# A change to a kernel

A Trainium2 kernel in raw Bass. Each change is traced through the code before it is run; then its result is given, and at the end why.

## The inputs

From the reference program:

~~~python
D_MODEL = 1024
BATCH = 1
SEQ = 256
DEPTH = 2
GRID_W = 64
CTX_LEN = 256
HEAD_DIM = 64
ROPE_THETA = 10000.0
NORM_EPS = 1e-6
NEG_INF = -1e30
SWA_HEADS = 8
SWA_KV_HEADS = 2
WINDOW = 128
BLOCK = 128
RWKV_HEADS = 8
RWKV_WIDTH = RWKV_HEADS * HEAD_DIM
DECAY_LORA = 64
AAA_LORA = 64
GATE_LORA = 128
RWKV_GN_EPS = 64e-5
DIFF_HEADS = 4
DIFF_V_DIM = 2 * HEAD_DIM
DIFF_SUBLN_EPS = 1e-5
N_BRANCHES = 3
D_FF = 2816
N_EXPERTS = 8
TOP_K = 2
D_FF_EXPERT = 3584
MOE_BLOCK = 128
N_DENSE = (DEPTH + 1) // 2
N_MOE = DEPTH // 2
SWA_Q = SWA_HEADS * HEAD_DIM
SWA_KV = SWA_KV_HEADS * HEAD_DIM
RWKV_SPLITS = (RWKV_WIDTH, RWKV_WIDTH, RWKV_WIDTH, DECAY_LORA, DECAY_LORA, AAA_LORA, AAA_LORA, GATE_LORA)
RWKV_COLS = 3 * RWKV_WIDTH + 2 * DECAY_LORA + 2 * AAA_LORA + GATE_LORA
DIFF_QK = DIFF_HEADS * 2 * HEAD_DIM
DIFF_V = DIFF_HEADS * DIFF_V_DIM
IN_SPLITS = (SWA_Q, SWA_KV, SWA_KV, RWKV_COLS, DIFF_QK, DIFF_QK, DIFF_V, N_BRANCHES * D_MODEL)
~~~

The reference program's inputs, by name, type and shape:

~~~text
x: float32 [1, 256, 1024]
c: float32 [1, 1024]
ctx: float32 [1, 256, 1024]
c_ctx: float32 [1024]
ada_w: float32 [2, 1024, 6144]
ada_b: float32 [2, 6144]
pre_mix_g: float32 [2, 1024]
post_mix_g: float32 [2, 1024]
pre_ffn_g: float32 [2, 1024]
post_ffn_g: float32 [2, 1024]
w_in: float32 [2, 1024, 7296]
swa_sink: float32 [2, 8]
rwkv_mu_prev: float32 [2, 1920]
rwkv_mu_next: float32 [2, 1920]
rwkv_w0: float32 [2, 2, 512]
rwkv_w_up: float32 [2, 2, 64, 512]
rwkv_a0: float32 [2, 2, 512]
rwkv_a_up: float32 [2, 2, 64, 512]
rwkv_g_up: float32 [2, 128, 512]
rwkv_k_k: float32 [2, 512]
rwkv_k_a: float32 [2, 512]
rwkv_r_k: float32 [2, 8, 64]
rwkv_lnx_g: float32 [2, 512]
rwkv_lnx_b: float32 [2, 512]
diff_lambda: float32 [2, 4, 64]
diff_subln_g: float32 [2, 128]
proj_swa: float32 [2, 512, 1024]
proj_rwkv: float32 [2, 512, 1024]
proj_diff: float32 [2, 512, 1024]
w_out: float32 [2, 1024, 1024]
ffn_w_gate: float32 [1, 1024, 2816]
ffn_w_up: float32 [1, 1024, 2816]
ffn_w_down: float32 [1, 2816, 1024]
router_w: float32 [1, 1024, 8]
moe_w_gate: float32 [1, 8, 1024, 3584]
moe_w_up: float32 [1, 8, 1024, 3584]
moe_w_down: float32 [1, 8, 3584, 1024]
~~~

## The kernel

This version passes the check below. Parts that the changes do not touch are left out, as marked.

~~~python
import math
from contextlib import ExitStack
import numpy as np
import concourse.bass as bass
from concourse import mybir
D = 1024
T = 512
SEQ = 256
KT = D // 128
HD = 64
CH = 64
NCH = T // CH
FF = 2816
FT = FF // 128
# ... lines 15 to 33 left out
def tables():
# ... lines 35 to 50 left out
    eye = np.eye(128, dtype=f)
# ... lines 52 to 63 left out
    low = np.arange(128)[:, None, None] >= 64
    stacked = np.concatenate([masks[0] * low, incl, np.ones((128, 2, 64), f)], 2).reshape(128, -1)
    masks = np.concatenate([np.stack(masks, 1).reshape(128, -1), stacked], 1).astype(f)
# ... lines 67 to 78 stand in the diff
M_STRICT_T, M_LEVEL, M_PAIR_T = 0, 1, 7
class Ring:
    def __init__(self, banks, full, free):
        self.banks, self.full, self.free = banks, full, free
        self.made = self.taken = self.due = 0
        self.jobs = {}
        self.starts = {}
    def start(self, name):
        self.starts[name] = self.made
    def begin(self, name):
        self.taken = self.starts[name]
    def claim(self):
        self.due = max(0, self.made - len(self.banks) + 1)
        return self.banks[self.made % len(self.banks)]
    def done(self, name=None):
        self.made += 1
        self.jobs[name] = self.made
    def take(self):
        self.taken += 1
        return self.banks[(self.taken - 1) % len(self.banks)]
class Stream:
# ... lines 100 to 109 left out
    def landed(self):
        return self.sems[self.arrived % len(self.sems)], self.in_count[self.arrived]
    def arrive(self):
        self.arrived += 1
        return self.slots[(self.arrived - 1) % len(self.slots)]
    def release(self, ring):
        self.released.append((ring.full, ring.made))
# ... lines 117 to 119 left out
    def __call__(self, sem, k=1):
        self.n[sem.name] = self.n.get(sem.name, 0) + k
        return self.n[sem.name]
def trunk(nc, io, out):
# ... lines 124 to 129 left out
    with ctx:
        def sb(name, shape, dt=f32):
            return ctx.enter_context(nc.sbuf_tensor(name, shape, dt))
        def sem(name):
            return ctx.enter_context(nc.semaphore(name))
        HT = sb("HT", [128, KT, T])
        AT = sb("AT", [128, KT, T])
        SLOTS, SLOT = 3, 4096
        WR = sb("WR", [128, SLOTS, SLOT])
        YA = sb("YA", [128, 4, T])
        YB = sb("YB", [128, 4, T])
# ... lines 141 to 144 left out
        mods = sb("mods", [128, 48, 2])
        coef = sb("coef", [128, 4, KT, 2])
        silc = sb("silc", [128, KT, 32])
        muc = sb("muc", [128, RT_TILES])
        cvec = sb("cvec", [128, 32])
        sink8, cv2 = cvec[:, 8:16], cvec[:, 16:20]
# ... lines 151 to 156 stand in the diff
        ar = sb("ar", [128, AR_W])
        def V(l, name, i=None):
# ... lines 159 to 161 left out
        def tb(name):
            a, w = TAB[name]
            return tab[:, a:a + w]
        eye, perm, swap, blk, ones = tb("eye"), tb("perm"), tb("swap"), tb("blk"), tb("ones")
        masks = tb("masks").rearrange("p (m d c) -> p m d c", m=8, d=2)
        stacked = tb("stacked").rearrange("p (d c) -> p d c", d=2)
        def area(at, n, w=T):
            return ar[:, at:at + n * w].rearrange("p (n w) -> p n w", n=n)
# ... lines 170 to 203 left out
        def ada_rows(l, j):
            return input_rows if j == 4 else (early_rows if j < 4 else late_rows if j < 10 else gap_rows)[j % 2]
        rope_tiles = [Qs[:, j, :] for j in range(4)] + [Ks[:, 0, :]] + [Qd[:, j, :] for j in range(4)] + \
                     [Kd[:, j, :] for j in range(4)]
        RES = area(0, KT)
# ... lines 209 to 214 stand in the diff
        hid = area(8192, FT)
        CAP, NB = 96, 3
# ... lines 217 to 224 left out
        SQm = area(18048, KT, SEQ)
        rt = area(20096, 2, 64)
        FA = YB[:, :, :].rearrange("p j (i t) -> p (j i) t", i=2)
# ... lines 228 to 230 left out
        A = Ring(banks[0:3], sem("a_full"), sem("a_free"))
        V_ = Ring(banks[3:6], sem("v_full"), sem("v_free"))
        S = Ring(banks[6:8], sem("s_full"), sem("s_free"))
        SC = Ring([banks[0], banks[1], banks[2], banks[6]], sem("scores_full"), sem("scores_free"))
# ... lines 235 to 245 left out
        vectors_in, consts_in = sem("vectors_in"), sem("consts_in")
        x_in = sem("x_in")
        spilled = sem("residual_spilled")
        reloaded = sem("residual_reloaded")
        stored = sem("stored")
        silc_ready = sem("silc_ready")
# ... lines 252 to 257 stand in the diff
        to_pe_a = sem("act_to_pe")
        to_pe_v = sem("vector_to_pe")
# ... lines 260 to 335 left out
        W = Stream(chunks, w_in, [WR[:, i, :] for i in range(SLOTS)])
        last = [WR[:, (len(chunks) - i) % SLOTS, :] for i in (3, 2, 1)]
# ... lines 338 to 341 left out
        landed, arrive, release = W.landed, W.arrive, W.release
# ... lines 343 to 348 left out
        C0s = (0, SEQ)
# ... lines 350 to 361 left out
        marks = {}
# ... lines 363 to 365 left out
        def _(pe):
            seen = Seen()
            pe.wait_ge(vectors_in, 16)
            def mm(o, lhsT, rhs, first, last):
                return pe.matmul(o, lhsT, rhs, start=first, stop=last)
            def ada_product(l, j):
                pe.wait_ge(*landed())
                w = arrive().rearrange("p (k n) -> p k n", k=KT)
                bank = A.claim()
                pe.wait_ge(A.free, A.due)
                for k in range(KT):
                    g = k % 4
                    last = mm(bank[32 * g:32 * g + 32, :], silc[:, k, :], w[:, k, :], k < 4, k >= 4)
                last.then_inc(A.full, 1)
                A.done(("ada", l, j))
                release(A)
            def ada_turn(l, j):
                pe.wait_ge(A.free, A.jobs[("ada", l, j)])
# ... lines 384 to 410 stand in the diff
                    pe.wait_ge(ring.free, ring.due)
                    for k in range(KT):
                        if first and i == 0:
                            pe.wait_ge(at_ready, seen(at_ready))
                        last = mm(bank[:, c0:T], w[:, k, 128 * i:128 * i + 128], (AT if src is None else src)[:, k, c0:T], k == 0,
                                  k == KT - 1)
                    last.then_inc(ring.full, 1)
                    ring.done((tag, i))
# ... lines 419 to 430 stand in the diff
                def through(lhs, rhs, name, j):
                    bank = A.claim()
                    pe.wait_ge(A.free, A.due)
                    mm(bank, lhs, rhs, True, True).then_inc(A.full, 1)
# ... lines 435 to 442 stand in the diff
                pe.wait_ge(*landed())
                w = arrive().rearrange("p (k n) -> p k n", k=KT)
# ... lines 445 to 448 left out
                pe.wait_ge(*landed())
                up = arrive()[:, 0:3 * 512].rearrange("p (i n) -> p i n", i=3)
                for n in range(8):
                    d, j = n // 4, n % 4
                    if j == 0:
                        pe.wait_ge(*landed())
# ... lines 455 to 703 left out
            def attention(l):
# ... lines 705 to 707 left out
                def beside(i):
# ... lines 709 to 798 left out
            def merge(l):
                c0 = C0s[l]
                for j in range(KT):
# ... lines 802 to 807 left out
                    if j < 4:
# ... lines 809 to 811 left out
                        mm(bank[:, c0:T], ones, SQd[:, j, c0:T], True, True).then_inc(A.full, 1)
# ... lines 813 to 816 left out
                pe.wait_ge(*landed())
                w = arrive().rearrange("p (k n) -> p k n", k=4)
                for j in range(KT):
# ... lines 820 to 840 stand in the diff
                        for g, ring in enumerate((A, V_)):
# ... lines 842 to 849 stand in the diff
                    release(V_)
                    if j == EARLY[0]:
                        S.start(("ada", 1))
                    if j in EARLY:
                        ada_product(1, EARLY.index(j))
                    if j - 1 in EARLY:
                        ada_turn(1, EARLY.index(j - 1))
                pe.wait_ge(V_.free, V_.jobs[("hid", l, FT - 1)])
                for j in range(KT):
                    pe.wait_ge(*landed())
                    w = arrive()[:, 0:FT * 128].rearrange("p (k n) -> p k n", k=FT)
                    bank = A.claim()
                    pe.wait_ge(A.free, A.due)
                    for k in range(FT):
                        last = mm(bank, w[:, k, :], hid[:, k, :], k == 0, k == FT - 1)
# ... lines 865 to 871 stand in the diff
                w = arrive()[:, 0:KT * NE].rearrange("p (k n) -> p k n", k=KT)
                bank = V_.claim()
# ... lines 874 to 881 left out
                for b in range(2):
                    for k4 in range(2):
                        bank = V_.claim()
                        pe.wait_ge(V_.free, V_.due)
                        for k in range(4):
                            last = pe.transpose(bank[:, 128 * k:128 * k + 128],
# ... lines 888 to 893 stand in the diff
                pe.wait_ge(V_.free, V_.due)
                mm(bank[:, 0:8], tb("tri"), sel[0], True, True)
                mm(bank[:, 8:16], ones, sel[0], True, False)
                mm(bank[:, 8:16], tb("tri"), sel[1], False, True)
                mm(bank[:, 16:24], ones, sel[0], True, False)
                last = mm(bank[:, 16:24], ones, sel[1], False, True)
# ... lines 900 to 906 stand in the diff
                    pe.wait_ge(A.free, A.made)
                    pe.wait_ge(V_.free, V_.made)
                    pe.wait_ge(S.free, S.made)
                    for p in (1, 2):
                        experts(p, A2, V2, S2, W2, used[1])
# ... lines 912 to 924 stand in the diff
                    for k4 in range(2):
# ... lines 926 to 954 left out
                def combine(e, piece):
                    ring = (A, V_)[e % 2]
# ... lines 957 to 971 left out
                def beside(e, name, s_, c):
# ... lines 973 to 981 left out
                def hidden(e, name, s_, ring):
                    n = WIDE[s_]
                    three = []
# ... lines 985 to 1005 left out
                def down(e, ring):
# ... lines 1007 to 1043 left out
                for e in range(NE):
# ... lines 1045 to 1049 left out
                    down(e, gate)
                for piece in range(2):
# ... lines 1052 to 1058 stand in the diff
                recurrence_output(l)
# ... lines 1060 to 1066 stand in the diff
            seen = Seen()
            act.dma_start(vec[:, :], io["vectors"]).then_inc(vectors_in, 16)
            act.dma_start(tab[:, :], io["tables"]).then_inc(consts_in, 16)
            act.dma_start(rep[:, :, :], io["repeated"]).then_inc(consts_in, 16)
            act.dma_start(HT[:, :, :], io["xt"].rearrange("(k p) t -> p k t", p=128)).then_inc(x_in, 16)
            act.wait_ge(vectors_in, 16)
            act.wait_ge(coef_ready, 1)
            own = {}
            def a(ins, s, wait=False):
                own[s.name] = own.get(s.name, 0) + 1
                ins.then_inc(s, 1)
                if wait:
                    act.wait_ge(s, own[s.name])
            def f(out, in_, func, **k):
                return act.activation(out, in_, func, **k)
            def free(ins, name=None):
                ins.then_inc(A.free, 1)
                if name is not None:
                    marks[name] = A.taken
            a(f(silc[:, :, 0:2], vec[:, 2 * VEC_L:2 * VEC_L + 16].rearrange("p (k s) -> p k s", s=2), ACT.Silu), silc_ready)
            def ada_row(l, j):
                bank = A.take()
                act.wait_ge(A.full, A.taken)
# ... lines 1090 to 1114 stand in the diff
                act.wait_ge(V_.free, V_.jobs[("low", l, 0)])
                f(thw[0:64, :], wdin[0:64, :], ACT.Tanh)
                a(f(thw1[64:128, :], wdin[64:128, :], ACT.Tanh), to_pe_a)
                act.wait_ge(V_.free, V_.jobs[("low", l, 2)])
# ... lines 1119 to 1209 left out
            def attention(l):
                its = items(l)
                c0 = C0s[l]
                for n in range(len(its) + 1):
                    if n < len(its):
# ... lines 1215 to 1219 left out
                        for c in range(2):
                            bank = SC.take()
                            act.wait_ge(SC.full, SC.taken)
                            f(Pb[:, n % 2, c, 0:nk], bank[:, 0:nk], ACT.Exp, scale=HD ** -0.5,
                              bias=st[:, n % 4, c, 1:2], accum_out=st[:, n % 4, c, 2:3]).then_inc(SC.free, 1)
# ... lines 1225 to 1249 left out
            def merge(l):
# ... lines 1251 to 1266 left out
                copies(l, c0, SQ, "mix")
            def copies(l, c0, sq, which):
# ... lines 1269 to 1281 stand in the diff
                    act.wait_ge(A.full, A.taken)
                    if n >= 2:
                        act.wait_ge(V_.free, V_.jobs[("hid", l, n - 2)])
                    free(f(htmp[:, n % 2, :], bank[:, :], ACT.Silu), ("silu", l, n))
                    if n % 2 and n // 2 in EARLY:
                        ada_row(1, EARLY.index(n // 2))
                copies(l, 0, AT, "ffn")
            def moe(l):
# ... lines 1290 to 1306 stand in the diff
                    return ring.banks[(ring.jobs[name] - 1) % len(ring.banks)]
                for e in range(NE):
                    gate = (A, V_)[e % 2]
                    for s_ in range(2):
                        if e:
                            act.wait_ge(S.full, S.jobs[("hidden", p, e - 1, (3, 6)[s_])])
                        for t in range(NB):
                            bank = full(gate, ("gate", p, e, s_, t))
                            f(hidm[s_][:, t, :], bank[:, 0:WIDE[s_]], ACT.Silu).then_inc(gate.free, 1)
                    if e:
                        act.wait_ge(S.full, S.jobs[("combine", p, e - 1, 1, 1)])
# ... lines 1318 to 1334 stand in the diff
            seen = Seen()
            own = {}
            chain = [dve_step]
            def v(ins, s=None, wait=True):
                s = s or chain[0]
                own[s.name] = own.get(s.name, 0) + 1
                ins.then_inc(s, 1)
                if wait:
                    dve.wait_ge(s, own[s.name])
            def vf(ins, wait=True):
                ins.then_inc(V_.free, 1)
                if wait:
                    dve.wait_ge(V_.free, V_.taken)
            TT, TS, STT = dve.tensor_tensor, dve.tensor_scalar, dve.scalar_tensor_tensor
# ... lines 1349 to 1353 left out
            dve.wait_ge(consts_in, 32)
            dve.wait_ge(x_in, 16)
            def ada_turned(l, j):
                bank = S.take()
                dve.wait_ge(S.full, S.taken)
                TT(mods[:, 4 * j:4 * j + 4, :], bank[:, 0:8].rearrange("p (i s) -> p i s", s=2),
                   V(l, "ada_b")[:, 4 * j:4 * j + 4].unsqueeze(2).to_broadcast([128, 4, 2]), ALU.add).then_inc(S.free, 1)
            def coefficients(l, n):
                m, g, add = ((8, "pre_mix", 1.0), (16, "post_mix", 0.0), (32, "pre_ffn", 1.0), (40, "post_ffn", 0.0))[n]
# ... lines 1363 to 1377 stand in the diff
                v(TT(muc[:, :], V(l, "mu_p"), V(l, "mu_n"), ALU.add))
                v(TS(muc[:, :], muc[:, :], -1.0, 1.0, ALU.mult, ALU.add))
                dst = [Rr[:, j, :] for j in range(4)] + [Rk[:, j, :] for j in range(4)] + \
                      [Rv[:, j, :] for j in range(4)] + [wdin, adin, gdin]
                v(dve.memset(thw[64:128, :], 0.0), wait=False)
                v(dve.memset(thw1[0:64, :], 0.0), wait=False)
                v(dve.memset(adin1[0:64, :], 0.0), wait=False)
                v(dve.memset(onesw, 1.0), wait=False)
                v(dve.memset(YA[:, :, :], 0.0), wait=False)
# ... lines 1387 to 1460 left out
            def operands(l, i, d):
# ... lines 1462 to 1468 left out
                v(STT(per_q(MV[:, b, 0, :])[:, qs, :], Rkk[:, :, c], -1.0, per_q(E2)[:, qs, :], ALU.mult, ALU.mult),
                  wait=False)
                v(TT(BK[b][:, qs, 0:64], bb, per_q(E3)[:, qs, :], ALU.mult), wait=False)
                v(TT(BK[b][:, qs, 64:128], kb, per_q(E3)[:, qs, :], ALU.mult), operands_ready if d else dve_step)
            def responses(l, i):
                for d in range(2):
                    qs = slice(4 * d, 4 * d + 4)
                    v(TT(per_q(MV[:, i % 2, 1, :])[:, qs, :], Rr[:, :, tokens(i, d)], per_q(E1)[:, qs, :], ALU.mult),
                      responses_ready if d else dve_step, wait=False)
            def recurrence(l):
# ... lines 1479 to 1511 left out
                def state(i):
                    e = eS[:, i % 4, 1, :]
                    v(TT(e, e, eS[:, (i + 1) % 4, 0, :], ALU.mult))
                    scale = e.unsqueeze(2).to_broadcast([128, 8, CH])
# ... lines 1516 to 1629 left out
            def attention(l):
                its = items(l)
                c0 = C0s[l]
                def maxima(n):
                    kind, u, qb = its[n]
                    nk = SEQ if qb < 2 else T
                    m, bias, e = (st[:, n % 4, :, i:i + 1] for i in (0, 1, 3))
                    for c in range(2):
                        dve.wait_ge(SC.full, SC.jobs[("sc", l, n, c)])
                        bank = SC.banks[(SC.jobs[("sc", l, n, c)] - 1) % 4]
                        if kind == "s" and qb >= 2:
                            k0 = 384 if qb == 2 else 256
# ... lines 1642 to 1695 left out
            def merged(l, b, j, g):
                c0 = C0s[l]
                dve.wait_ge(A.free, marks[("sgb", l, b, j)])
# ... lines 1699 to 1702 left out
            def merge(l):
# ... lines 1704 to 1708 left out
                for j in range(4):
                    dve.wait_ge(A.free, marks[("dfroot", l, j)])
                    v(dve.reciprocal(RS[:, 1, c0:T], RS[:, 0, c0:T]), to_act)
                    ins = STT(YC[:, j, c0:T], YC[:, j, c0:T], cvec[:, 7:8], RS[:, 1, c0:T], ALU.mult, ALU.mult)
# ... lines 1713 to 1746 stand in the diff
                v(dve.tensor_copy(rt[:, 0, 0:8], bank[:, 0:NE]))
                vf(dve.tensor_copy(rt[:, 1, 0:8], bank[:, NE:2 * NE]))
# ... lines 1749 to 1763 left out
                for b in range(2):
                    for k4 in range(2):
# ... lines 1766 to 1779 stand in the diff
                        for b in range(2):
                            v(TS(rt[:, b, 56:64], rt[:, b, 56:64], -float(CAP), None, ALU.add))
# ... lines 1782 to 1788 stand in the diff
                    return ring.banks[(ring.jobs[name] - 1) % len(ring.banks)]
                def select(e):
                    for b in range(2):
# ... lines 1792 to 1794 left out
                        v(ins, chain[0] if b == 0 else to_pe_v, wait=False)
                def weigh(e):
                    for b in range(2):
                        r = rt[:, b, :]
                        for y, (n, c0, c1) in enumerate(((2, 0, 64), (4, 64, 96))):
# ... lines 1800 to 1802 left out
                            v(ins, to_pe_v if (b, y) == (1, 1) else chain[0], wait=False)
# ... lines 1804 to 1845 left out
                    for c in range(4, 7):
                        hidden_kept(e, c)
# ... lines 1848 to 1859 stand in the diff
                recurrence_output(l)
# ... lines 1861 to 1867 stand in the diff
            xt = io["xt"].rearrange("(k p) t -> p k t", p=128)
            pool.wait_ge(to_pool, 1)
            pool.dma_start(RES[:, :, :], xt).then_inc(reloaded, 16)
            pool.wait_ge(h_ready, 2 * KT)
            pool.dma_start(spill.rearrange("(k p) t -> p k t", p=128), HT[:, :, SEQ:T]).then_inc(spilled, 16)
# ... lines 1873 to 1881 stand in the diff
                i = n % len(W.slots)
                for at, src in W.chunks[n]:
                    size = src.shape[1] * src.shape[2]
                    dst = W.slots[i][:, at:at + size].rearrange("p (k n) -> p k n", k=src.shape[1])
                    sp.dma_start(dst, src).then_inc(W.sems[i], 16)
            for n in range(W.arrived):
                if n >= SLOTS:
                    sp.wait_ge(*W.released[n - SLOTS])
                load(W, n)
            for n in range(W1.arrived):
                if n < 2:
                    sp.wait_ge(*W.released[W.arrived - 3 + n])
                elif n < 4:
                    sp.wait_ge(h_ready, 3 * KT)
                elif n == 4:
                    sp.wait_ge(*W.released[W.arrived - 1])
                elif n == 5:
                    sp.wait_ge(V_.full, V_.jobs["tokens_turned"])
                else:
                    sp.wait_ge(*W1.released[n - len(roomy)])
                load(W1, n)
            sp.wait_ge(flag_ready, 1)
            crowded = sp.value_load(flag[0:1, 0:1], min_val=0, max_val=1)
            with sp.If(crowded > 0):
                sp.wait_ge(*W1.released[-1])
                for n in range(W2.arrived):
# ... lines 1908 to 1913 stand in the diff
    a = {n: np.ascontiguousarray(inputs[n]) for n in NAMES}
    f = np.float32
# ... lines 1916 to 1939 left out
~~~

## The check

Each version is built for the chip and then run in the instruction-level simulator with its race detector on. The run must end, and the outputs must be finite and agree with the reference within bounds. A version can fail by a data race, a semaphore race, a deadlock, NaN or inf, wrong values, a read of memory that it has not written, or a refusal by the build. The simulator fills memory that was never written with NaN and refuses most reads of bytes that still belong to an earlier tile.

## Change 1, to the kernel above

~~~diff
--- before.py
+++ after.py
@@ -67,12 +67,13 @@
     return np.concatenate([eye, perm, swap, blk, np.ones((128, 128), f), cosT, sinT, band, masks,
                            np.broadcast_to(np.arange(128, dtype=f), (128, 128)),
                            np.triu(np.ones((128, 128), f), 1),
-                           np.stack([np.arange(128) % 32 == s for s in range(2)], 1).astype(f)], 1)
+                           np.stack([np.arange(128) % 32 == i for s in range(2) for i in (0, 1 + s, 3 + s)],
+                                    1).astype(f)], 1)
 TAB = {}
 _at = 0
 for _n, _w in [("eye", 128), ("perm", 128), ("swap", 128), ("blk", 128), ("ones", 128), ("cos", 256), ("sin", 256),
                ("band", 256), ("masks", 8 * 128), ("stacked", 2 * 192), ("iota", 128),
-               ("tri", 128), ("pick", 2)]:
+               ("tri", 128), ("sums", 6)]:
     TAB[_n] = (_at, _w)
     _at += _w
 TAB_W = _at
@@ -151,6 +152,10 @@
         RS = sb("RS", [128, 2, T])
         eS = sb("eS", [128, 4, 2, 8])
         st = eS[:, :, :, 0:4]
+        nrm = sb("nrm", [128, 24])
+        sums = nrm[:, 0:12].rearrange("p (b i) -> p b i", i=3)
+        h_sum, root1, root2 = (nrm[:, 12 + 4 * i:16 + 4 * i] for i in range(3))
+        diag = [RS[:, i, :] for i in range(2)]
         rti = sb("rti", [128, 2, 8], u32)
         flag = sb("flag", [1, 1], mybir.dt.int32)
         AR_W = 21064
@@ -209,6 +214,9 @@
         MG = HT
         MO = area(4096, KT)
         SQ = area(8192, KT)
+        HM = {"mix": area(15872, KT), "ffn": area(0, KT)}
+        sum_rows = ar[:, 19968:20480]
+        sw = ar[:, 20480:20992].rearrange("p (i k c) -> p i k c", i=2, k=KT)
         sgb = rtmp
         sgd8 = area(15872, KT)
         mtmp = ar[:, 19968:20480]
@@ -252,6 +260,11 @@
         coef_ready = sem("coef_ready")
         h_ready = sem("h_ready")
         sq_ready = sem("sq_ready")
+        mo_copied = sem("mixer_output_copied")
+        hm_ready = sem("residual_products_ready")
+        sw_ready = sem("sum_weights_ready")
+        root_ready, diag_ready = sem("token_roots_ready"), sem("diagonals_ready")
+        new_sum_ready = sem("new_residual_sum_ready")
         at_scaled = sem("at_scaled")
         at_ready = sem("at_ready")
         dve_step = sem("dve_step")
@@ -384,27 +397,65 @@
                 bank = S.claim()
                 pe.wait_ge(S.free, S.due)
                 for i in range(4):
-                    last = mm(bank[:, 2 * i:2 * i + 2], ada_rows(l, j)[:, 128 * i:128 * i + 128], tb("pick"), True, True)
+                    last = mm(bank[:, 2 * i:2 * i + 2], ada_rows(l, j)[:, 128 * i:128 * i + 128], tb("sums")[:, 0:2], True, True)
                 last.then_inc(S.full, 1)
                 S.done(("turn", l, j))
             def ada():
                 pe.wait_ge(silc_ready, seen(silc_ready))
                 S.start(("ada", 0))
                 for j in range(4):
+                    if j == 3:
+                        sums_turned("first", 0)
                     ada_product(0, j)
                     if j == 0:
                         pe.wait_ge(consts_in, 32)
                     else:
                         ada_turn(0, j - 1)
+                    if j == 2:
+                        squares_summed("first", 0, AT, range(KT))
                 ada_turn(0, 3)
-            def squares_sum(l, n, c0, src, wait):
-                bank = A.claim()
-                pe.wait_ge(A.free, A.due)
-                for k in range(n):
-                    wait(k)
-                    last = mm(bank[:, c0:T], ones, src[:, k, c0:T], k == 0, k == n - 1)
-                last.then_inc(A.full, 1)
-                A.done()
+                spread("first", 0)
+            def squares_summed(name, c0, src, order):
+                pe.wait_ge(sw_ready, seen(sw_ready))
+                bank = V_.claim()
+                pe.wait_ge(V_.free, V_.due)
+                for n, k in enumerate(order):
+                    pe.wait_ge(sq_ready, seen(sq_ready))
+                    g = n % 4
+                    last = mm(bank[32 * g:32 * g + 32, c0:T], sw[:, 0, k, :], src[:, k, :], n < 4, n >= 4)
+                last.then_inc(V_.full, 1)
+                V_.done(("sums", name))
+            def pair_summed(name, c0, k0, squares, products, squared):
+                bank = V_.claim()
+                if k0 == 0:
+                    pe.wait_ge(sw_ready, seen(sw_ready))
+                    pe.wait_ge(V_.free, V_.due)
+                for k in (k0, k0 + 1):
+                    for i, x in enumerate((squares, products)):
+                        g = 2 * (k % 2) + i
+                        if i == 0:
+                            pe.wait_ge(A.free, A.jobs[squared(k)])
+                        else:
+                            pe.wait_ge(hm_ready, seen(hm_ready))
+                        last = mm(bank[32 * g:32 * g + 32, c0:T], sw[:, i, k, :], x[:, k, c0:T], k0 == 0, k0 == KT - 2)
+                if k0 == KT - 2:
+                    last.then_inc(V_.full, 1)
+                    V_.done(("sums", name))
+            def sums_turned(name, c0):
+                pe.wait_ge(V_.free, V_.jobs[("sums", name)])
+                bank = S.claim()
+                pe.wait_ge(S.free, S.due)
+                for b in range(c0 // 128, 4):
+                    last = mm(bank[:, 4 * b:4 * b + 3], sum_rows[:, 128 * b:128 * b + 128],
+                              tb("sums")[:, 3 * (b // 2):3 * (b // 2) + 3], True, True)
+                last.then_inc(S.full, 1)
+                S.done(("sums", name))
+            def spread(name, c0, i=0):
+                pe.wait_ge(diag_ready, seen(diag_ready))
+                bank = S.claim()
+                pe.wait_ge(S.free, S.due)
+                mm(bank[:, c0:T], ones, diag[i][:, c0:T], True, True).then_inc(S.full, 1)
+                S.done(("spread", name, i))
             def feature_major(w, n_tiles, c0, ring, tag, src=None, first=False, beside=None):
                 for i in range(n_tiles):
                     bank = ring.claim()
@@ -419,12 +470,10 @@
                     if beside:
                         beside(i)
             def recurrence_inputs(l):
-                def tile(w, i, name, first=False):
+                def tile(w, i, name):
                     bank = V_.claim()
                     pe.wait_ge(V_.free, V_.due)
                     for k in range(KT):
-                        if first:
-                            pe.wait_ge(at_ready, seen(at_ready))
                         last = mm(bank, w[:, k, 128 * i:128 * i + 128], AT[:, k, :], k == 0, k == KT - 1)
                     last.then_inc(V_.full, 1)
                     V_.done((name, l, i))
@@ -435,8 +484,17 @@
                     A.done((name, l, j))
                 pe.wait_ge(*landed())
                 w = arrive()[:, 0:KT * 384].rearrange("p (k n) -> p k n", k=KT)
+                three = []
                 for i in range(3):
-                    tile(w, i, "low", i == 0)
+                    three.append(V_.claim())
+                    pe.wait_ge(V_.free, V_.due)
+                    V_.done(("low", l, i))
+                for k in range(KT):
+                    pe.wait_ge(at_ready, seen(at_ready))
+                    for i in range(3):
+                        last = mm(three[i], w[:, k, 128 * i:128 * i + 128], AT[:, k, :], k == 0, k == KT - 1)
+                        if k == KT - 1:
+                            last.then_inc(V_.full, 1)
                 release(V_)
                 S.start(("inputs", l))
                 ada_product(l, 4)
@@ -820,21 +878,40 @@
                     merge_proj(l, 2, j, w[:, :, 128 * j:128 * j + 128])
                 release(V_)
                 pe.wait_ge(V_.free, V_.jobs[("merge", l, 2, KT - 1)])
+                def summed(n):
+                    if n in (2, 4, 6):
+                        pair_summed(("mix", l), c0, n - 2, SQ, HM["mix"], lambda k: (("wo", l, k // 4), k % 4))
                 for j in range(2):
                     pe.wait_ge(*landed())
                     w = arrive().rearrange("p (k n) -> p k n", k=KT)
-                    feature_major(w, 4, c0, A, ("wo", l, j), src=MG)
+                    feature_major(w, 4, c0, A, ("wo", l, j), src=MG, beside=lambda i: summed(4 * j + i))
                     release(A)
+                ada_product(l, 10)
+                pair_summed(("mix", l), c0, KT - 2, SQ, HM["mix"], lambda k: (("wo", l, k // 4), k % 4))
                 S.start(("gap", l))
-                ada_product(l, 10)
-                squares_sum(l, KT, c0, SQ, lambda k: pe.wait_ge(A.free, A.jobs[(("wo", l, k // 4), k % 4)]))
+                sums_turned(("mix", l), c0)
                 ada_product(l, 11)
+                spread(("mix", l), c0, 0)
+                spread(("mix", l), c0, 1)
+            def ffn(l):
+                pe.wait_ge(*landed())
+                w = arrive().rearrange("p (g k n) -> p g k n", g=2, k=KT)
+                four = []
+                for i in range(2):
+                    for g, ring in enumerate((A, V_)):
+                        four.append((i, g, ring, ring.claim()))
+                        pe.wait_ge(ring.free, ring.due)
+                        ring.done(("hid", l, i))
+                for k in range(KT):
+                    pe.wait_ge(at_ready, seen(at_ready))
+                    for i, g, ring, bank in four:
+                        last = mm(bank, w[:, g, k, 128 * i:128 * i + 128], AT[:, k, :], k == 0, k == KT - 1)
+                        if k == KT - 1:
+                            last.then_inc(ring.full, 1)
+                release(V_)
                 ada_turn(l, 10)
                 ada_turn(l, 11)
-            def norm(c0):
-                squares_sum(0, KT, c0, AT, lambda k: pe.wait_ge(sq_ready, seen(sq_ready)))
-            def ffn(l):
-                for j in range(FT // 2):
+                for j in range(1, FT // 2):
                     pe.wait_ge(*landed())
                     w = arrive().rearrange("p (g k n) -> p g k n", g=2, k=KT)
                     for i in range(2):
@@ -842,8 +919,6 @@
                             bank = ring.claim()
                             pe.wait_ge(ring.free, ring.due)
                             for k in range(KT):
-                                if (j, i, g) == (0, 0, 0):
-                                    pe.wait_ge(at_ready, seen(at_ready))
                                 last = mm(bank, w[:, g, k, 128 * i:128 * i + 128], AT[:, k, :], k == 0, k == KT - 1)
                             last.then_inc(ring.full, 1)
                             ring.done(("hid", l, 2 * j + i))
@@ -865,7 +940,13 @@
                     last.then_inc(A.full, 1)
                     A.done(("dn", l, j))
                     release(A)
-                squares_sum(l, KT, 0, AT, lambda k: pe.wait_ge(A.free, A.jobs[("dn", l, k)]))
+                    if j in (2, 4, 6):
+                        pair_summed(("ffn", l), 0, j - 2, AT, HM["ffn"], lambda k: ("dn", l, k))
+                pair_summed(("ffn", l), 0, KT - 2, AT, HM["ffn"], lambda k: ("dn", l, k))
+                S.start(("down", l))
+                sums_turned(("ffn", l), 0)
+                spread(("ffn", l), 0, 0)
+                spread(("ffn", l), 0, 1)
             def moe(l):
                 pe.wait_ge(at_ready, seen(at_ready, KT))
                 pe.wait_ge(*landed())
@@ -888,6 +969,8 @@
                                                 AT[:, 4 * k4 + k, SEQ + 128 * b:SEQ + 128 * b + 128], eye)
                         last.then_inc(V_.full, 1)
                         V_.done("tokens_turned")
+                ada_turn(l, 10)
+                ada_turn(l, 11)
                 pe.wait_ge(to_pe_v, seen(to_pe_v))
                 sel = [rt[:, b, 48:56] for b in range(2)]
                 bank = V_.claim()
@@ -900,7 +983,6 @@
                 last.then_inc(V_.full, 1)
                 V_.done()
                 experts(0, A, V_, S, W1, used[0])
-                A.start("after_experts")
                 pe.wait_ge(flag_ready, 1)
                 crowded = pe.value_load(flag[0:1, 0:1], min_val=0, max_val=1)
                 with pe.If(crowded > 0):
@@ -912,13 +994,11 @@
                     pe.wait_ge(A2.free, A2.made)
                     pe.wait_ge(V2.free, V2.made)
                     pe.wait_ge(S2.free, S2.made)
-                bank = A.claim()
-                pe.wait_ge(A.free, A.due)
-                for k in range(KT):
-                    pe.wait_ge(sq_ready, seen(sq_ready))
-                    last = mm(bank[:, SEQ:T], ones, SQm[:, k, :], k == 0, k == KT - 1)
-                last.then_inc(A.full, 1)
-                A.done()
+                V_.start("after_experts")
+                S.start("after_experts")
+                squares_summed("last", SEQ, SQm, range(KT))
+                sums_turned("last", SEQ)
+                spread("last", SEQ)
             def experts(p, A, V_, S, W, used):
                 def gather(e):
                     pe.wait_ge(to_pe_v, seen(to_pe_v))
@@ -1052,7 +1132,6 @@
                     combine(NE - 1, piece)
             ada()
             for l in range(2):
-                norm(0)
                 recurrence_inputs(l)
                 S.start(("steps", l))
                 recurrence(l)
@@ -1060,7 +1139,6 @@
                 attention_inputs(l)
                 attention(l)
                 merge(l)
-                norm(C0s[l])
                 (ffn if l == 0 else moe)(l)
         @block.scalar
         def _(act):
@@ -1090,25 +1168,35 @@
                 if j not in (0, 1, 4, 5, 6, 10, 11):
                     act.wait_ge(S.full, S.jobs[("turn", l, j - 2)])
                 free(f(ada_rows(l, j), bank[:, :], ACT.Copy))
-            def root(c0, n, eps_col, name):
-                bank = A.take()
-                act.wait_ge(A.full, A.taken)
-                free(f(RS[:, 0, c0:T], bank[:, c0:T], ACT.Sqrt, scale=1.0 / n, bias=cvec[:, eps_col:eps_col + 1]), name)
-            def norm(l, c0, which):
-                if l == 0 and which == "mix":
-                    act.wait_ge(x_in, 16)
-                    act.wait_ge(consts_in, 32)
-                for k in range(KT):
-                    if l or which == "ffn":
-                        act.wait_ge(h_ready, seen(h_ready))
-                    a(f(AT[:, k, c0:T], HT[:, k, c0:T], ACT.Square), sq_ready)
-                root(c0, D, 0, ("root", l, which))
+            def token_root(out, in_):
+                a(f(out, in_, ACT.Sqrt, scale=1.0 / D, bias=cvec[:, 0:1]), root_ready)
+            def both_roots(name, c0):
+                b = slice(c0 // 128, 4)
+                act.wait_ge(S.free, S.jobs[("sums", name)])
+                token_root(root1[:, b], sums[:, b, 0])
+                if name[0] == "mix":
+                    ada_row(name[1], 11)
+                act.wait_ge(new_sum_ready, seen(new_sum_ready))
+                token_root(root2[:, b], h_sum[:, b])
+            def shifts(c0, m):
                 for k in range(KT):
                     for s in range(c0 // SEQ, 2):
                         act.wait_ge(at_scaled, seen(at_scaled))
                         ins = f(AT[:, k, SEQ * s:SEQ * s + SEQ], AT[:, k, SEQ * s:SEQ * s + SEQ], ACT.Identity,
-                                bias=mods[:, (0 if which == "mix" else 24) + k, s:s + 1])
+                                bias=mods[:, m + k, s:s + 1])
                     a(ins, at_ready)
+            def ada():
+                ada_row(0, 0)
+                act.wait_ge(x_in, 16)
+                act.wait_ge(consts_in, 32)
+                for k in range(KT):
+                    a(f(AT[:, k, :], HT[:, k, :], ACT.Square), sq_ready)
+                ada_row(0, 1)
+                ada_row(0, 2)
+                act.wait_ge(S.free, S.jobs[("sums", "first")])
+                token_root(root2, sums[:, :, 0])
+                ada_row(0, 3)
+                shifts(0, 0)
             def recurrence_inputs(l):
                 if l:
                     act.wait_ge(spilled, 16)
@@ -1269,13 +1357,12 @@
                 for k in range(KT):
                     bank = A.take()
                     act.wait_ge(A.full, A.taken)
-                    f(MO[:, k, c0:T], bank[:, c0:T], ACT.Copy)
+                    a(f(MO[:, k, c0:T], bank[:, c0:T], ACT.Copy), mo_copied)
                     free(f(sq[:, k, c0:T], bank[:, c0:T], ACT.Square))
                 if which == "mix":
                     ada_row(l, 10)
-                root(c0, D, 0, ("postroot", l, which))
-                if which == "mix":
-                    ada_row(l, 11)
+                both_roots((which, l), c0)
+                shifts(c0, 24 if which == "mix" else 0)
             def ffn(l):
                 for n in range(FT):
                     bank = A.take()
@@ -1290,17 +1377,17 @@
                 for b in range(2):
                     act.wait_ge(lam_in, seen(lam_in))
                     a(f(rt[:, b, 27:28], rt[:, b, 26:27], ACT.Exp), lam_out)
-                experts(0, A, V_, S)
-                A.begin("after_experts")
                 act.wait_ge(flag_ready, 1)
                 crowded = act.value_load(flag[0:1, 0:1], min_val=0, max_val=1)
+                experts(0, A, V_, S)
                 with act.If(crowded > 0):
                     for p in (1, 2):
                         experts(p, A2, V2, S2)
                 act.wait_ge(to_act, seen(to_act))
                 for k in range(KT):
                     a(f(SQm[:, k, :], FA[:, k, :], ACT.Square), sq_ready)
-                root(SEQ, D, 0, ("postroot", l, "ffn"))
+                act.wait_ge(S.free, S.jobs[("sums", "last")])
+                token_root(root1[:, 2:4], sums[:, 2:4, 0])
             def experts(p, A, V_, S):
                 def full(ring, name):
                     act.wait_ge(ring.full, ring.jobs[name])
@@ -1318,17 +1405,14 @@
                     for y in range(2):
                         bank = full(gate, ("y", p, e, y))
                         f(Ysb[:, y, :], bank[:, :], ACT.Copy).then_inc(gate.free, 1)
-            for j in range(4):
-                ada_row(0, j)
+            ada()
             for l in range(2):
-                norm(l, 0, "mix")
                 recurrence_inputs(l)
                 recurrence(l)
                 recurrence_output(l)
                 attention_inputs(l)
                 attention(l)
                 merge(l)
-                norm(l, C0s[l], "ffn")
                 (ffn if l == 0 else moe)(l)
         @block.vector
         def _(dve):
@@ -1363,15 +1447,97 @@
                 dve.wait_ge(S.free, S.taken)
                 v(STT(coef[:, n, :, :], mods[:, m:m + 8, :], add,
                       V(l, g).unsqueeze(2).to_broadcast([128, 8, 2]), ALU.add, ALU.mult))
-            def norm(l, c0, which):
-                dve.wait_ge(A.free, marks[("root", l, which)])
-                v(dve.reciprocal(RS[:, 1, c0:T], RS[:, 0, c0:T]))
-                ci = 0 if which == "mix" else 2
+            def sum_weights(ci=None):
+                v(dve.memset(sw[:, :, :, :], 0.0))
+                if ci is None:
+                    v(dve.memset(sw[:, 0, :, 0:1], 1.0), sw_ready)
+                else:
+                    v(dve.memset(sw[:, 0, :, 0:1], 1.0), wait=False)
+                    v(TT(sw[:, 0, :, 1:3], coef[:, ci, :, :], coef[:, ci, :, :], ALU.mult), wait=False)
+                    v(dve.tensor_copy(sw[:, 1, :, 3:5], coef[:, ci, :, :]), sw_ready)
+            def token_sums(c0):
+                bank = V_.take()
+                dve.wait_ge(V_.full, V_.taken)
+                vf(dve.tensor_copy(sum_rows[:, c0:T], bank[:, c0:T]), wait=False)
+                bank = S.take()
+                dve.wait_ge(S.full, S.taken)
+                b = slice(c0 // 128, 4)
+                dve.tensor_copy(sums[:, b, :], bank[:, 0:16].rearrange("p (b i) -> p b i", i=4)[:, b, 0:3]) \
+                    .then_inc(S.free, 1)
+                dve.wait_ge(S.free, S.taken)
+            def diagonal(i, r, c0):
+                b = slice(c0 // 128, 4)
+                n = 4 - c0 // 128
+                dve.wait_ge(root_ready, seen(root_ready))
+                v(dve.reciprocal(r[:, b], r[:, b]))
+                v(TT(diag[i].rearrange("p (b t) -> p b t", b=4)[:, b, :], eye.unsqueeze(1).to_broadcast([128, n, 128]),
+                     r[:, b].unsqueeze(2).to_broadcast([128, n, 128]), ALU.mult), diag_ready, wait=False)
+            def spread():
+                bank = S.take()
+                dve.wait_ge(S.full, S.taken)
+                return bank
+            def first_norm():
+                token_sums(0)
+                v(dve.tensor_copy(h_sum, sums[:, :, 0]))
+                diagonal(0, root2, 0)
+                for j in (2, 3):
+                    ada_turned(0, j)
+                coefficients(0, 0)
+                bank = spread()
                 for k in range(KT):
-                    for s in range(c0 // SEQ, 2):
-                        c = slice(SEQ * s, SEQ * s + SEQ)
-                        v(STT(AT[:, k, c], HT[:, k, c], coef[:, ci, k, s:s + 1], RS[:, 1, c], ALU.mult, ALU.mult),
+                    for c in halves(0):
+                        s = c.start // SEQ
+                        v(STT(AT[:, k, c], HT[:, k, c], coef[:, 0, k, s:s + 1], bank[:, c], ALU.mult, ALU.mult),
                           at_scaled, wait=False)
+                dve.wait_ge(at_scaled, own[at_scaled.name])
+                dve.sem_inc(S.free, 1)
+            def halves(c0):
+                return [slice(SEQ * s, SEQ * s + SEQ) for s in range(c0 // SEQ, 2)]
+            def products(c0, which, old):
+                for k in range(KT):
+                    dve.wait_ge(mo_copied, seen(mo_copied))
+                    v(TT(HM[which][:, k, c0:T], old[:, k, c0:T], MO[:, k, c0:T], ALU.mult), hm_ready, wait=False)
+            def both_norms(c0, ci, cn, old):
+                token_sums(c0)
+                b = slice(c0 // 128, 4)
+                diagonal(0, root1, c0)
+                t = sums[:, b, 1]
+                v(TT(t, t, root1[:, b], ALU.mult))
+                v(STT(t, sums[:, b, 2], 2.0, t, ALU.mult, ALU.add))
+                v(TT(t, t, root1[:, b], ALU.mult))
+                v(TT(h_sum[:, b], h_sum[:, b], t, ALU.add), new_sum_ready)
+                diagonal(1, root2, c0)
+                r1 = spread()
+                r2 = None
+                for k in range(KT):
+                    for c in halves(c0):
+                        s = c.start // SEQ
+                        v(STT(MO[:, k, c], MO[:, k, c], coef[:, ci, k, s:s + 1], r1[:, c], ALU.mult, ALU.mult),
+                          wait=c.stop == T)
+                    if k == KT - 1:
+                        dve.sem_inc(S.free, 1)
+                    for c in halves(c0):
+                        v(TT(HT[:, k, c], old[:, k, c], MO[:, k, c], ALU.add), h_ready if c.stop == T else dve_step,
+                          wait=c.stop == T)
+                    if c0 == 0:
+                        dve.wait_ge(dve_step, own[dve_step.name])
+                    if k == 0:
+                        r2 = spread()
+                    for c in halves(c0):
+                        s = c.start // SEQ
+                        v(STT(AT[:, k, c], HT[:, k, c], coef[:, cn, k, s:s + 1], r2[:, c], ALU.mult, ALU.mult),
+                          at_scaled, wait=False)
+                dve.wait_ge(at_scaled, own[at_scaled.name])
+                dve.sem_inc(S.free, 1)
+            def last_norm():
+                token_sums(SEQ)
+                diagonal(0, root1, SEQ)
+                bank = spread()
+                c = slice(SEQ, T)
+                for k in range(KT):
+                    x = FA[:, k, :]
+                    v(STT(x, x, coef[:, 3, k, 1:2], bank[:, c], ALU.mult, ALU.mult))
+                    v(TT(HT[:, k, c], HT[:, k, c], x, ALU.add), h_ready, wait=False)
             def recurrence_inputs(l):
                 if l:
                     dve.wait_ge(spilled, 16)
@@ -1713,34 +1879,30 @@
                     v(ins, dve_step if j < 3 else to_pe_v)
                 for j in range(KT):
                     merged(l, 2, j, sgd8[:, j, :])
+                sum_weights(1)
                 dve.wait_ge(reloaded, 16 * (l + 1))
-                post(l, c0, "mix", lambda k, c: MO[:, k, c], RES)
+                products(c0, "mix", RES)
                 S.begin(("gap", l))
-                ada_turned(l, 10)
-                ada_turned(l, 11)
-                coefficients(l, 3)
-            def post(l, c0, which, src, old=HT):
-                dve.wait_ge(A.free, marks[("postroot", l, which)])
-                v(dve.reciprocal(RS[:, 1, c0:T], RS[:, 0, c0:T]))
-                ci = 1 if which == "mix" else 3
-                for k in range(KT):
-                    for s in range(c0 // SEQ, 2):
-                        c = slice(SEQ * s, SEQ * s + SEQ)
-                        x = src(k, c)
-                        v(STT(x, x, coef[:, ci, k, s:s + 1], RS[:, 1, c], ALU.mult, ALU.mult))
-                        v(TT(HT[:, k, c], old[:, k, c], x, ALU.add), dve_step if s == 0 else h_ready)
+                both_norms(c0, 1, 2, RES)
             def ffn(l):
                 for n in range(FT):
                     dve.wait_ge(A.free, marks[("silu", l, n)])
                     bank = V_.take()
                     dve.wait_ge(V_.full, V_.taken)
                     vf(TT(hid[:, n, :], htmp[:, n % 2, :], bank[:, :], ALU.mult), wait=False)
+                    if n == 1:
+                        ada_turned(l, 10)
+                        ada_turned(l, 11)
+                        coefficients(l, 3)
+                        sum_weights(3)
                     if n == 2 * EARLY[0] + 1:
                         S.begin(("ada", 1))
                     if n % 2 and n // 2 - 1 in EARLY:
                         ada_turned(1, EARLY.index(n // 2 - 1))
                 coefficients(1, 0)
-                post(l, 0, "ffn", lambda k, c: MO[:, k, c])
+                products(0, "ffn", HT)
+                S.begin(("down", l))
+                both_norms(0, 3, 0, HT)
             def moe(l):
                 bank = V_.take()
                 dve.wait_ge(V_.full, V_.taken)
@@ -1766,14 +1928,17 @@
                         bank = V_.take()
                         dve.wait_ge(V_.full, V_.taken)
                         vf(dve.tensor_copy(Atok[:, b, 512 * k4:512 * k4 + 512], bank[:, :]), wait=False)
+                ada_turned(l, 10)
+                ada_turned(l, 11)
+                coefficients(l, 3)
                 bank = V_.take()
                 dve.wait_ge(V_.full, V_.taken)
                 v(dve.tensor_copy(rt[:, 0, 56:64], bank[:, 0:8]))
                 v(dve.tensor_copy(rt[:, 1, 56:64], bank[:, 8:16]))
                 vf(dve.tensor_reduce(cvec[:, 20:21], bank[:, 16:24], AX.X, ALU.max))
                 v(TS(flag[0:1, 0:1], cvec[0:1, 20:21], float(CAP), None, ALU.is_gt), flag_ready)
+                crowded = dve.value_load(flag[0:1, 0:1], min_val=0, max_val=1)
                 experts(0, A, V_, S)
-                crowded = dve.value_load(flag[0:1, 0:1], min_val=0, max_val=1)
                 with dve.If(crowded > 0):
                     chain[0] = dve_step2
                     for p in (1, 2):
@@ -1782,7 +1947,9 @@
                         experts(p, A2, V2, S2)
                     chain[0] = dve_step
                 v(dve.memset(cvec[:, 3:4], 0.0), to_act)
-                post(l, SEQ, "ffn", lambda k, c: FA[:, k, :])
+                V_.begin("after_experts")
+                S.begin("after_experts")
+                last_norm()
             def experts(p, A, V_, S):
                 def full(ring, name):
                     dve.wait_ge(ring.full, ring.jobs[name])
@@ -1848,12 +2015,12 @@
                 combined(NE - 1, 0)
                 combined(NE - 1, 1)
                 dve.wait_ge(S.free, S.jobs[("combine", p, NE - 1, 1, 1)])
+            sum_weights()
             S.begin(("ada", 0))
-            for j in range(4):
+            for j in range(2):
                 ada_turned(0, j)
-            coefficients(0, 0)
+            first_norm()
             for l in range(2):
-                norm(l, 0, "mix")
                 recurrence_inputs(l)
                 S.begin(("steps", l))
                 recurrence(l)
@@ -1861,7 +2028,6 @@
                 attention_inputs(l)
                 attention(l)
                 merge(l)
-                norm(l, C0s[l], "ffn")
                 (ffn if l == 0 else moe)(l)
         @block.gpsimd
         def _(pool):
@@ -1873,9 +2039,6 @@
             pool.wait_ge(spilled, 16)
             pool.wait_ge(to_pool, 2)
             pool.dma_start(RES[:, :, SEQ:T], spill.rearrange("(k p) t -> p k t", p=128)).then_inc(reloaded, 16)
-            pool.wait_ge(h_ready, 4 * KT)
-            pool.dma_start(out.rearrange("(k p) t -> p k t", p=128), HT[:, :, SEQ:T]).then_inc(stored, 16)
-            pool.wait_ge(stored, 16)
         @block.sync
         def _(sp):
             def load(W, n):
@@ -1908,6 +2071,11 @@
                     if n >= len(roomy):
                         sp.wait_ge(*W2.released[n - len(roomy)])
                     load(W2, n)
+            for i in range(4):
+                k = slice(2 * i, 2 * i + 2)
+                sp.wait_ge(h_ready, 3 * KT + 2 * i + 2)
+                sp.dma_start(out.rearrange("(k p) t -> p k t", p=128)[:, k, :], HT[:, k, SEQ:T]).then_inc(stored, 16)
+            sp.wait_ge(stored, 64)
 NAMES = ["w_in", "ada_w", "rwkv_w_up", "rwkv_a_up", "rwkv_g_up", "proj_swa", "proj_rwkv", "proj_diff", "w_out",
          "ffn_w_gate", "ffn_w_up", "ffn_w_down", "router_w", "moe_w_gate", "moe_w_up", "moe_w_down"]
 def layout(inputs):
~~~

### Trace

1. The diff, in order.
- Table `pick` (2 columns) becomes `sums` (6 columns).
- New SBUF `nrm`, plus `diag` over `RS`. New views in `ar`: `HM`, `sum_rows`, `sw`.
- New semaphores: `mo_copied`, `hm_ready`, `sw_ready`, `root_ready`, `diag_ready`, `new_sum_ready`.
- PE: `squares_sum` and `norm` go. `squares_summed`, `pair_summed`, `sums_turned` and `spread` come, on rings V_ and S.
- PE: first low-rank tiles and first ffn tiles run k-outermost. `ada_turn` 10 and 11 move to ffn/moe. The tail of moe is rewritten.
- ACT: `root`/`norm` become `token_root`, `both_roots`, `shifts` and `ada`. `copies` increments `mo_copied`. The load of the flag moves.
- DVE: `sum_weights`, `token_sums`, `diagonal`, `first_norm`, `products`, `both_norms` and `last_norm` replace `norm` and `post`.
- Pool loses the store of the output; SP does it in four pieces.

2. Table: for s=0 the list is i = 0, 1, 3; for s=1 it is 0, 2, 4. `ada_turn` takes columns 0:2, which select rows with p%32 == 0 and 1. These are the old `pick` columns. Blocks b=0,1 take columns 0:3 (rows 0,1,3) and b=2,3 take 3:6 (rows 0,2,4). `sw` puts 1.0 in column 0, squared coefs in 1:3 and plain coefs in 3:5, so the rows agree.

3. Space inside `ar`: `HM["mix"]` is 15872 to 19968, `sum_rows` 19968 to 20480, `sw` 20480 to 20992 (2*8*32 = 512), against AR_W 21064. `hid` ends at 8192+22*512 = 19456, below `sum_rows`. At the end `SQm` is 18048 to 20096 and `rt` 20096 to 20224. The last sums write `sum_rows[:, 256:512]`, 20224 to 20480, clear of both. Whether left-out attention or expert views cross `sw` cannot be settled from the printed lines.

4. First norm: can PE and DVE meet? DVE runs `sum_weights()`, whose last `v(..., sw_ready)` makes `sw_ready` 1. PE waits `seen(sw_ready)` = 1. ACT squares eight tiles after `x_in`, raising `sq_ready` to 8; PE waits 1 through 8. Output quadrants are 32*g. The first four matmuls start, one per quadrant, and the next four accumulate. The Trainium skill's PSUM page gives zero regions per bank and quadrant, so the four groups do not clear each other. DVE copies the bank (V_.free), PE turns it into S, DVE copies `sums` (S.free). ACT waits `S.jobs[("sums","first")]` before the root. S order on PE is turn 0, turn 1, sums, turn 2, turn 3, spread. DVE takes two turns, the sums, turns 2 and 3, and the spread: matched.

5. Merge, layer 0: pairs k=0,1 / 2,3 / 4,5 are issued at n=2,4,6, and 6,7 after `ada_product(l, 10)`. `V_.claim()` without `done` returns the same bank each time, and only `k0 == 0` waits on `sw_ready` and V_.free. At k=0 PE waits `A.free` for the square of tile 0 and `hm_ready` 1; at the last tile `hm_ready` 8. DVE makes each product after `mo_copied` 1 to 8. Starts are k0==0 for quadrants 0 to 3 and stops are k0==6. This closes.

6. Could ring S stall in `both_norms`? PE order after `S.start(("gap", l))` is sums, spread 0, spread 1, turn 10, turn 11. Two banks exist, and spread 1 needs only the sums bank free. DVE holds spread 0 until k=7 and reads spread 1 from k=0. Turn 10 waits for spread 0, released by `dve.sem_inc(S.free, 1)` behind a wait on the STT, so completion is covered. `root_ready` and `new_sum_ready` advance in pairs with their waits. ACT does `ada_row(l, 11)` between the roots, while PE has already issued product 11 without needing diagonal 0. No stall.

7. First ffn block: four banks, two of A and two of V_, are claimed with their waits before the k loop. Only the k=7 matmul of each carries the increment. `at_ready` is waited eight times, and `shifts` adds eight. The low-rank block uses exactly three V_ banks the same way. DVE takes turns 10 and 11 at n=1; PE issues them right after this block. `sum_weights(3)` follows: its memset of `sw` comes after `token_sums` saw V_.full of the mix pairs, so PE has finished with the old weights.

8. Down projection: `AT` holds squares, `HM["ffn"]` holds products at 0 to 4096. DVE overwrites `AT` only after V_.full of the sums. This closes too.

9. Count `sw_ready` over the whole kernel. Increments come only from `sum_weights`, one per call whichever branch is taken. Its calls are:
- `sum_weights()` before the loop: 1.
- `sum_weights(1)` in merge of layer 0: 2.
- `sum_weights(3)` in ffn of layer 0: 3.
- `sum_weights(1)` in merge of layer 1: 4.
Neither the moe hunks of DVE nor `last_norm` calls it. The name is new, so unchanged left-out lines cannot.

10. The waits on PE: `Seen.__call__` adds k=1 and returns the total, so each `seen(sw_ready)` asks for one more.
- `squares_summed("first", ...)`: 1.
- `pair_summed(("mix", 0), ...)`, k0==0: 2.
- `pair_summed(("ffn", 0), ...)`, k0==0: 3.
- `pair_summed(("mix", 1), ...)`, k0==0: 4.
- `squares_summed("last", SEQ, SQm, range(KT))`: 5.
The last asks for 5 while the total is 4 for ever.

11. Is that wait bypassed? It is the first line of `squares_summed`, unconditional, outside the `If`. PE therefore stops there. DVE in `last_norm` runs `token_sums(SEQ)` and waits `V_.full`, which only that blocked product would raise. ACT waits `S.free` for ("sums","last"), and SP waits `h_ready` 3*KT+2 = 26, while `h_ready` stands at 24. No engine can issue another increment of `sw_ready`.

12. Weighing: ring orders, quadrant groups and buffer extents printed in the diff hold. Unseen views over `sw` stay open but are only possible faults. The fifth wait on `sw_ready` against four increments is certain on every schedule, so the forecast is that the run reaches the last norm and hangs.

Verdict before the run: it deadlocks (chance of passing: 4 in 100).

### Result

The version deadlocked.

~~~text
DeadlockException: Deadlock detected!
simulate(): machine quiescent with 8 timeline(s) still parked — deadlock:
  The program has branches, so an instruction said to be still to come may never run.
  Core 0: PE is stuck at I-27076 (EventSemaphore, just before kernel.py:383): sum_weights_ready (Sem141) is 4 and must be >= 5. Everything found on this core that adds to it has run; DVE I-33129 (TensorCopy, kernel.py:1457) is the last in program order.
  Core 0: DVE is stuck at I-34589 (TensorCopy, kernel.py:1461): v_full (Sem102) is 340 and must be >= 341. PE I-27091 (Matmult, kernel.py:383) would add 1, but comes 8 instructions after I-27076, where PE is stuck.
  Core 0: PL is stuck at I-35977 (EventSemaphore, just after kernel.py:2041): barrier_Pool_Activation_PE_DVE_SP_gather (Sem96) is 0 and must be >= 4. ACT I-35968 (Drain, just after kernel.py:1159) would add 1, but comes 2 instructions after I-29402, where ACT is stuck; 3 more instructions would add to it.
  Core 0: SP is stuck at I-35955 (DMACopy, kernel.py:2077): h_ready (Sem137) is 24 and must be >= 26. DVE I-34600 (TensorTensor, kernel.py:1540) would add 1, but comes 6 instructions after I-34589, where DVE is stuck; 7 more instructions would add to it.
  Core 0: ACT is stuck at I-29402 (Activation, kernel.py:1159): s_free (Sem105) is 259 and must be >= 260. DVE I-34591 (TensorCopy, kernel.py:1465) would add 1, but comes 1 instruction after I-34589, where DVE is stuck.
~~~

## Trying a fix

Steps 9 to 11 found it: PE at I-27076 needs sum_weights_ready 5 and has 4. The repair must supply a fifth publication; calling `sum_weights()` after the experts also rewrites `sw`, so it depends on no expert view sparing those bytes.

~~~diff
--- before.py
+++ after.py
@@ -1948,4 +1948,5 @@
                     chain[0] = dve_step
                 v(dve.memset(cvec[:, 3:4], 0.0), to_act)
+                sum_weights()
                 V_.begin("after_experts")
                 S.begin("after_experts")
~~~

`sw_ready` reaches 5 on both branches, outside the `If`, and DVE needs nothing from the last product to get there. `sw` gets ones in column 0 and zeros elsewhere. DVE writes it after the last combine is full, so earlier readers should be done. SP's four waits, 26 to 32, match eight `h_ready` increments. The remaining risk is a fault the hang hid in the last norm, or a left-out expert view still in use. Chance of passing: 86 in 100.

The patched version passed the check.

The run confirms that a fifth increment removes the hang; the patched version was not run on a chip. The patch cures it. "must supply a fifth publication" is too narrow: PE had already waited for 4 before its layer 1 mix pairs, so taking the wait out of `squares_summed` and putting it in `ada()`, before the call, would also balance the count. The patch gives up little: DVE repeats two memsets, and the last sums wait for them.

## Why change 1 failed

The rule is the code's own count: each `seen(sw_ready)` asks for one more increment, so each such wait needs one more increment from a `sum_weights` call. Before the change the last norm multiplied by `ones` from the table and waited only for its squares and its bank, so no weights semaphore could hold it. A chip would hang as well: the Trainium skill's page on debugging hangs names unsatisfiable semaphore waits as a cause. Not run on a chip.

The trace in hindsight. The forecast of the trace was right. Steps 9 and 10 decided it, and step 11 named the blocked engines except Pool, which the message shows at the exit barrier. Step 3 left open whether unprinted views cross `sw` at 20480 to 20992, and the runs do not settle it: the patched version writes `sw` afresh after the experts, so its pass does not show that the old weights last until then. The ring orders of steps 4 to 8 fit a run that reached the last norm, and the patched version passed with them unchanged.

To carry over. When a helper that carries a counted wait is reused in a new place, list every increment of that semaphore over the whole kernel and compare the total with the last target asked for, above all where the reuse has no matching producer call.
